# A change to a kernel

A Trainium2 kernel in Tile for eight cores. Each change is traced through the code before it is run; then its result is given, and at the end why.

## The inputs

From the reference program:

~~~python
D_MODEL = 1024
BATCH = 1
SEQ = 256
DEPTH = 2
HEAD_DIM = 64
N_ATTN_HEADS = 8
N_SGU_GROUPS = 8
ATTN_WIDTH = N_ATTN_HEADS * HEAD_DIM
SGU_WIDTH = N_SGU_GROUPS * HEAD_DIM
MIX_WIDTH = ATTN_WIDTH + SGU_WIDTH
IN_COLS = 3 * ATTN_WIDTH + N_ATTN_HEADS + 2 * SGU_WIDTH
Q_BLOCK = 128
CHUNK = 128
D_FF_DENSE = 2816
N_EXPERTS = 8
TOP_K = 2
D_FF_EXPERT = 3584
N_MOD = 6
EPS = 1e-6
N_DENSE = (DEPTH + 1) // 2
N_MOE = DEPTH // 2
kernel_name = "hybrid_fox_sgu_moe_block"
_drawn_inputs = setup_float32
def setup_float32(seed: int = 0) -> dict:
    key = jax.random.key(0)
    ks = jax.random.split(key, 24)
    f32 = jnp.float32
    D = D_MODEL
    def nrm(k, shape, scale):
        return jax.random.normal(k, shape, f32) * scale
    def gain(k, shape):
        return 1.0 + 0.02 * jax.random.normal(k, shape, f32)
    return {
        "x": jax.random.normal(ks[0], (BATCH, SEQ, D), f32),
        "c": jax.random.normal(ks[1], (BATCH, D), f32),
        "w_ada": nrm(ks[2], (DEPTH, D, N_MOD * D), 0.1 * D ** -0.5),
        "b_ada": nrm(ks[3], (DEPTH, N_MOD * D), 0.01),
        "g_pre_mix": gain(ks[4], (DEPTH, D)),
        "g_post_mix": gain(ks[5], (DEPTH, D)),
        "g_pre_ffn": gain(ks[6], (DEPTH, D)),
        "g_post_ffn": gain(ks[7], (DEPTH, D)),
        "w_in": nrm(ks[8], (DEPTH, D, IN_COLS), D ** -0.5),
        "b_forget": jax.random.uniform(ks[9], (DEPTH, N_ATTN_HEADS), f32, 1.0, 5.0),
        "g_v": gain(ks[10], (DEPTH, SGU_WIDTH)),
        "w_spatial": nrm(ks[11], (DEPTH, N_SGU_GROUPS, CHUNK, CHUNK), 0.5 * CHUNK ** -0.5),
        "b_spatial": 1.0 + nrm(ks[12], (DEPTH, N_SGU_GROUPS, CHUNK), 0.1),
        "g_out_attn": gain(ks[13], (DEPTH, ATTN_WIDTH)),
        "g_out_sgu": gain(ks[14], (DEPTH, SGU_WIDTH)),
        "w_out": nrm(ks[15], (DEPTH, MIX_WIDTH, D), MIX_WIDTH ** -0.5),
        "w_gate_up_dense": nrm(ks[16], (N_DENSE, D, 2 * D_FF_DENSE), D ** -0.5),
        "w_down_dense": nrm(ks[17], (N_DENSE, D_FF_DENSE, D), D_FF_DENSE ** -0.5),
        "w_router": nrm(ks[18], (N_MOE, D, N_EXPERTS), D ** -0.5),
        "w_gate_up_exp": nrm(ks[19], (N_MOE, N_EXPERTS, D, 2 * D_FF_EXPERT), D ** -0.5),
        "w_down_exp": nrm(ks[20], (N_MOE, N_EXPERTS, D_FF_EXPERT, D), D_FF_EXPERT ** -0.5),
    }
def setup_float32(seed=0):
    import zlib
    import numpy as np
    out = dict(_drawn_inputs(seed))
    spreads = {}
    factors = {'g_v': 2.96}
    for name, (base, spread) in spreads.items():
        noise = np.random.default_rng([zlib.crc32(name.encode()), seed]).standard_normal(out[name].shape)
        drawn = base * np.exp(spread * noise) if base else spread * noise
        out[name] = __import__('jax').numpy.asarray(drawn.astype(out[name].dtype))
    for name, factor in factors.items():
        out[name] = (out[name] * factor).astype(out[name].dtype)
    return out
def setup_inputs():
    return {k: jnp.asarray(v).astype(jnp.bfloat16) for k, v in setup_float32(0).items()}
~~~

## The kernel

This version passes the check below. Parts that the changes do not touch are left out, as marked.

~~~python
from contextlib import ExitStack
from concourse import mybir, bass
from concourse.masks import make_identity
A = ("core_a", "core_b", "hbm")
BF = mybir.dt.bfloat16
F16 = mybir.dt.float16
F32 = mybir.dt.float32
U32 = mybir.dt.uint32
ACT = mybir.ActivationFunctionType
OP = mybir.AluOpType
AX = mybir.AxisListType
EPS = 1e-6
RG = [list(range(8))]
LNEXP = "natural_log_exp_and_others"
GELU = "gelu_apprx_tanh_and_others"
SILU = "silu_and_others"
GC = 0.044715
GS = 2 * 0.7978845608028654
def input_shard_spec():
    return {
        "b_forget": (None, A),
        "g_v": (None, A),
        "w_spatial": (None, A, None, None),
        "b_spatial": (None, A, None),
        "g_out_attn": (None, A),
        "g_out_sgu": (None, A),
        "w_down_dense": (None, A, None),
        "w_gate_up_exp": (None, "core_a", None, None),
        "w_down_exp": (None, "core_a", ("core_b", "hbm"), None),
    }
def kernel(tc, ins, outs):
# ... lines 32 to 43 left out
    ):
# ... lines 45 to 48 left out
        def psum(shape, dt=F32):
            if front_open:
                return pp.tile(shape, dt, name="ps", tag="ps")
            return psx(shape, dt)
        epst = cp.tile([128, 1], F32, name="epst")
        nc.vector.memset(epst[:], EPS)
        def table(name):
            nc.scalar.preload_act_table_set(name)
        def rsqrt(dst, src, scale):
            nc.scalar.activation(dst, src, ACT.Ln, scale=scale, bias=epst[:])
            nc.scalar.activation(dst, dst, ACT.Exp, scale=-0.5)
        queue = []
        def enqueue(dst, srcv):
            queue.append((dst, srcv))
        def release(n, after=None):
            for _ in range(n):
                if not queue:
                    return
                dst, srcv = queue.pop(0)
                if callable(dst):
                    dst = dst()
                d = nc.sync.dma_start(out=dst, in_=srcv)
                if after is not None:
                    tc.add_manual_dep(d.ins, after.ins.name,
                                      mybir.DependencyInfo(mybir.DependencyClass.Sync, mybir.DependencyReason.DATA))
        def warm(n, after=None):
            for i in range(n):
                mm = nc.tensor.matmul(wps[:], lhsT=wrm[:, 0:128], rhs=wrm[:], start=True, stop=True)
                if i == 0 and after is not None:
                    tc.add_manual_dep(mm.ins, after.ins.name,
                                      mybir.DependencyInfo(mybir.DependencyClass.Sync, mybir.DependencyReason.DATA))
        cstk = wk.tile([8, 128], BF, name="cstk", tag="dq0")
        nc.sync.dma_start(out=cstk[:], in_=ins["c"].rearrange("o (k p) -> (o k) p", p=128))
        xnat = wk.tile([128, 2, 1024], BF, name="xnat", tag="xnat")
        nc.sync.dma_start(out=xnat[:], in_=ins["x"][0].rearrange("(b p) d -> p b d", p=128))
        adasrc = [ins["w_ada"][l].rearrange("(k p) f -> p k f", p=128) for l in range(2)]
        wa0a = wk.tile([128, 8, 256], BF, name="wa0a", tag="ed1")
        nc.sync.dma_start(out=wa0a[:], in_=adasrc[0][:, :, bass.ds(pid * 256, 256)])
        stka = wk.tile([18, 128], BF, name="stka", tag="dq1")
        stk = cp.tile([48, 128], BF, name="stk")
        stkc = wk.tile([4, 128], BF, name="stkc", tag="lg")
        stkb = wk.tile([10, 128], BF, name="stkb", tag="G1")
        PTb = cp.tile([128, 10], F32, name="PTb")
        def b_ada(dst, l, o, st):
            nc.sync.dma_start(out=dst, in_=ins["b_ada"][l][bass.ds(pid * st + o, st)].rearrange("(k p) -> k p", p=128))
        b_ada(stka[0:2, :], 0, 0, 256)
        nc.sync.dma_start(out=stka[2:18, :], in_=ins["g_pre_mix"].rearrange("l (k p) -> (l k) p", p=128))
        def mixer_w(l):
            wn = wk.tile([128, 8, 132], BF, name=f"wn{l}", tag="wn")
            wt = wk.tile([128, 8, 192], BF, name=f"wt{l}", tag="wt")
            wo = wk.tile([128, 1024], BF, name=f"wo{l}", tag="wo")
            s = ins["w_in"][l].rearrange("(k p) f -> p k f", p=128)
            enqueue(wn[:, :, 64:128], s[:, :, bass.ds(pid * 64 + 2056, 64)])
            enqueue(wn[:, :, 128:129], s[:, :, bass.ds(pid + 1536, 1)])
            for dst, o in ((wt[:, :, 0:64], 0), (wt[:, :, 64:128], 1544), (wt[:, :, 128:192], 512), (wn[:, :, 0:64], 1024)):
                enqueue(dst, s[:, :, bass.ds(pid * 64 + o, 64)])
            enqueue(wo[64:128, :], ins["w_out"][l][bass.ds(pid * 64 + 512, 64), :])
            enqueue(wo[0:64, :], ins["w_out"][l][bass.ds(pid * 64, 64), :])
            return wn, wt, wo
        mw = [mixer_w(0), None]
        release(3)
        bfg = cp.tile([128, 2], BF, name="bfg")
        nc.sync.dma_start(out=bfg[:], in_=ins["b_forget"].rearrange("l o -> (l o)").partition_broadcast(128))
        wsp = cp.tile([128, 2, 128], BF, name="wsp")
        nc.sync.dma_start(out=wsp[:], in_=ins["w_spatial"].rearrange("l g t s -> t (l g) s"))
        bsb = cp.tile([128, 2, 128], BF, name="bsb")
        xo_nat = wk.tile([32, 1024], BF, name="xo_nat", tag="xo_nat")
# ... lines 116 to 123 left out
        wa0b = wk.tile([128, 8, 512], BF, name="wa0b", tag="eg0")
        for h in range(2):
            enqueue(wa0b[:, 4 * h:4 * h + 4, :], adasrc[0][:, 4 * h:4 * h + 4, bass.ds(pid * 512 + 2048, 512)])
        wdg = [wk.tile([128, 8, 352], BF, name=f"wdg{w}", tag=("eg1", "ed2")[w]) for w in range(2)]
        gsrc = ins["w_gate_up_dense"][0].rearrange("(k p) f -> p k f", p=128)
        for w in range(2):
            for h in range(w + 1):
                K = slice(4 * h, 4 * h + 4) if w else slice(0, 8)
                enqueue(wdg[w][:, K], gsrc[:, K, bass.ds(pid * 352 + 2816 * w, 352)])
        wdd = wk.tile([128, 3, 1024], BF, name="wdd", tag="oh")
# ... lines 134 to 136 left out
        wa1 = wk.tile([128, 8, 768], BF, name="wa1", tag="eg2")
# ... lines 138 to 140 left out
        wr_b = cp.tile([128, 8, 8], BF, name="wr_b")
        enqueue(wr_b[:], ins["w_router"][0].rearrange("(k p) e -> p k e", p=128))
        FG = ((0, 2), (2, 2), (4, 3))
        ew = {}
        def expert_loads(e, pool):
            s1 = ins["w_gate_up_exp"][0][e].rearrange("(k p) f -> p k f", p=128)
            s2 = ins["w_down_exp"][0][e].rearrange("(c p) d -> p c d", p=128)
            def tiles(g, cn):
                def f():
                    if (e, g) not in ew:
                        ew[e, g] = (pool.tile([128, 8, 2, cn * 128], BF, name=f"eg{g}", tag=f"eg{g}"),
                                    pool.tile([128, cn, 1024], BF, name=f"ed{g}", tag=f"ed{g}"))
                    return ew[e, g]
                return f
            for g, (c0, cn) in enumerate(FG):
                tl = tiles(g, cn)
                for w in range(2):
                    n = 2 if (e, g, w) == (1, 2, 1) else 4
                    for h in range(8 // n):
                        K = slice(n * h, n * h + n)
                        enqueue(lambda tl=tl, w=w, K=K: tl()[0][:, K, w, :],
                                s1[:, K, bass.ds(quarter * 896 + (w * 3584 + c0 * 128), cn * 128)])
                for h in range(2):
                    N = slice(512 * h, 512 * h + 512)
# ... lines 165 to 170 left out
        wrm = cp.tile([128, 512], BF, name="wrm")
        nc.vector.memset(wrm[:], 0.0)
        wps = pw.tile([128, 512], F32, name="wps")
        id32 = cp.tile([128, 128], F32, name="id32")
        make_identity(nc, id32[:])
        idb = cp.tile([128, 128], BF, name="idb")
        nc.vector.tensor_copy(idb[:], id32[:])
        idh = cp.tile([128, 128], F16, name="idh")
        nc.vector.tensor_copy(idh[:], id32[:])
        onesb = cp.tile([128, 128], BF, name="onesb")
        nc.vector.memset(onesb[:], 1.0)
        ones64 = cp.tile([128, 128], BF, name="ones64")
        nc.vector.memset(ones64[:], 1.0 / 64)
        onesh = cp.tile([128, 128], F16, name="onesh")
# ... lines 185 to 188 left out
        csil = cp.tile([128, 8], F32, name="csil")
        nc.scalar.activation(csil[:], pc8[:], ACT.Silu)
        table(LNEXP)
        warm(7)
        chl = cp.tile([128, 8, 2], F16, name="chl")
        nc.vector.tensor_copy(chl[:, :, 0], csil[:])
        nc.vector.tensor_tensor(chl[:, :, 1], csil[:], chl[:, :, 0], op=OP.subtract)
        uo = wk.tile([128, 256], F32, name="uo", tag="t1")
# ... lines 197 to 199 left out
        uoh = cp.tile([128, 256], F16, name="uoh")
        nc.vector.tensor_copy(uoh[:], uo[:])
        cb32 = wk.tile([128, 256], F32, name="cb32", tag="hfa")
# ... lines 203 to 205 left out
        cbb = cp.tile([128, 256], BF, name="cbb")
        nc.vector.tensor_copy(cbb[:], cb32[:])
        iot = wk.tile([128, 256], F32, name="iot", tag="t2")
        nc.gpsimd.iota(iot[:], pattern=[[1, 256]], base=1, channel_multiplier=0, allow_small_or_imprecise_dtypes=True)
        ioth = cp.tile([128, 256], F16, name="ioth")
        nc.vector.tensor_copy(ioth[:], iot[:])
        sv = cp.tile([128, 2, 128], F16, name="sv")
        nc.gpsimd.memset(sv[:, :, 0:64], 0.0)
        shf = cp.tile([32, 224], F16, name="shf")
        nc.vector.memset(shf[:], 0.0)
        nc.vector.tensor_copy(shf[:, 96:128], id32[0:32, 0:32])
        qtab = cp.tile([128, 4], F32, name="qtab")
# ... lines 218 to 220 left out
        qf = cp.tile([128, 2], F32, name="qf")
        ss = wk.tile([128, 2], F32, name="ss")
        xsq = wk.tile([128, 2, 1024], BF, name="xsq", tag="hT")
# ... lines 224 to 226 left out
        xr = wk.tile([128, 2], F32, name="xr")
        rsqrt(xr[:], ss[:], 1.0 / 1024)
        def mod_part(name, w, n, bias, cc, i, ma):
            pm = psum([128, n, 2])
            for j in range(n):
                for k in range(8):
                    nc.tensor.matmul(pm[:, j, :], lhsT=w[:, k, j * 128:(j + 1) * 128], rhs=chl[:, k, :],
                                     start=(k == 0), stop=(k == 7))
            mm = cp.tile([128, n], F32, name=f"mm{name}")
            fin = nc.vector.tensor_reduce(mm[:], pm[:], axis=AX.X, op=OP.add)
            nc.vector.tensor_tensor(mm[:], mm[:], bias() if callable(bias) else bias, op=OP.add)
            inc = cc.remote_dma_broadcast_einops(ma[:], mm[:], remote_sem=cc.sems[i], repeat="R p j -> S p R j")
            return inc, fin
        def phase(*tiles):
            return tc.collective(replica_groups=RG, shared_outs=[t[:] for t in tiles], sems=len(tiles))
        def mixer_tiles():
            return [wk.tile([128, 8, 4], F32, name="stg", tag="stg")] + [
                wk.tile([128, 8, 288], F16, name=f"rc{i}", tag=f"rc{'AS'[i]}") for i in range(2)]
        def affine(name, g, sc):
            t = cp.tile([128, 8], F32, name=name)
            nc.vector.scalar_tensor_tensor(t[:], sc, 1.0, g, op0=OP.add, op1=OP.mult)
            return t[:]
        PTa = cp.tile([128, 18], F32, name="PTa")
        def first_bias():
            pTa = psum([128, 18], BF)
            nc.tensor.transpose(pTa[:], stka[:], idb[0:18, 0:18])
            nc.vector.tensor_copy(PTa[:], pTa[:])
            return PTa[:, 0:2]
        X = cp.tile([128, 8, 32], F32, name="X")
        PTc = cp.tile([128, 4], F32, name="PTc")
        PT = cp.tile([128, 48], F32, name="PT")
        wspT = [cp.tile([128, 128], BF, name=f"wspT{l}") for l in range(2)]
        bfg32 = cp.tile([128, 2], F32, name="bfg32")
        def late_setup():
            pws = psum([128, 2, 128], BF)
            for l in range(2):
                nc.tensor.transpose(pws[:, l, :], wsp[:, l, :], idb[:])
            nc.vector.tensor_scalar(bfg32[:], bfg[:], -1.0, None, op0=OP.mult)
            def dve():
                for l in range(2):
                    nc.vector.tensor_tensor(wspT[l][:], pws[:, l, :], uoh[:, 0:128], op=OP.mult)
            return dve
        def late_params():
            pT = psum([128, 4], BF)
            nc.tensor.transpose(pT[:], stkc[:], idb[0:4, 0:4])
            nc.vector.tensor_copy(PTc[:], pT[:])
        def late_gains():
            pT = psum([128, 48], BF)
            nc.tensor.transpose(pT[:], stk[:], idb[0:48, 0:48])
            nc.vector.tensor_copy(PT[:], pT[:])
        def own_tokens():
            px = psum([128, 8, 32], BF)
            for k in range(8):
                nc.tensor.transpose(px[:, k, :], xo_nat[:, k * 128:(k + 1) * 128], idb[0:32, 0:32])
            nc.vector.tensor_copy(X[:], px[:])
        def gain(which, l):
            return PT[:, 16 * which + 8 * l:16 * which + 8 * l + 8]
        def bc_t(v):
            return v.unsqueeze(2).broadcast_to([128, 8, 32])
        def bc_k(v):
            return v.unsqueeze(1).broadcast_to([128, 8, 32])
        def v8(ap):
            return ap.rearrange("p (k t) -> p k t", k=8)
        def vtk(ap):
            return ap.rearrange("p (t k) -> p k t", k=8)
        HALF = (slice(0, 4), slice(4, 8))
        def half_t(v, h):
            return v[:, HALF[h]].unsqueeze(2).broadcast_to([128, 4, 32])
        def half_k(v):
            return v.unsqueeze(1).broadcast_to([128, 4, 32])
        def rstd(src, tag, nwarm, mid):
            sq = wk.tile([128, 8, 32], BF, name="sq", tag="sq")
            for h in range(2):
                nc.scalar.activation(sq[:, HALF[h]], src[h], ACT.Square)
            mid()
            pr = psum([128, 32])
            for k in range(8):
                nc.tensor.matmul(pr[:], lhsT=onesb[:], rhs=sq[:, k, :], start=(k == 0), stop=(k == 7))
            warm(nwarm)
            r = wk.tile([128, 32], F32, name="rs", tag=tag)
            rsqrt(r[:], pr[:], 1.0 / 1024)
            return half_k(r[:])
        def post(y, G, nwarm=8):
            t1 = wk.tile([128, 8, 32], F32, name="t1", tag="t1")
            def mid():
                for h in range(2):
                    nc.vector.tensor_tensor(t1[:, HALF[h]], y[h], half_t(G, h), op=OP.mult)
            rb = rstd(y, "rpost", nwarm, mid)
            for h in range(2):
                nc.vector.tensor_tensor(t1[:, HALF[h]], t1[:, HALF[h]], rb, op=OP.mult)
            for h in range(2):
                nc.vector.tensor_tensor(X[:, HALF[h]], X[:, HALF[h]], t1[:, HALF[h]], op=OP.add)
        def pre(A_, B_, dst, nwarm=16):
            t2 = wk.tile([128, 8, 32], F32, name="t2", tag="t2")
            def mid():
                for h in range(2):
                    nc.vector.tensor_tensor(t2[:, HALF[h]], X[:, HALF[h]], half_t(A_, h), op=OP.mult)
            rb = rstd([X[:, HALF[h]] for h in range(2)], "rpre", nwarm, mid)
            for h in range(2):
                nc.vector.tensor_tensor(t2[:, HALF[h]], t2[:, HALF[h]], rb, op=OP.mult)
            for h in range(2):
                fin = nc.vector.tensor_tensor(dst[:, HALF[h]], t2[:, HALF[h]], half_t(B_, h), op=OP.add)
            return fin
        def send_h(cc, i, hT, hs):
            inc = cc.remote_dma_broadcast_einops(hT[:], hs[:], remote_sem=cc.sems[i], repeat="R p e -> S p R e")
            cc.wait_inc(cc.sems[i], inc, acquire=[hT[:]])
            return hT[:].rearrange("p r (t k) -> p k (r t)", k=8)
        def h_tile():
            return wk.tile([128, 8, 256], F16, name="hT", tag="hT")
        def reduce_sum(rc):
            py = [psum([128, 128]) for _ in range(2)]
            for h in range(2):
                for r in range(8):
                    nc.tensor.matmul(py[h][:], lhsT=idh[:], rhs=rc[:, r, 128 * h:128 * h + 128], start=(r == 0), stop=(r == 7))
            return [p[:].rearrange("p (k t) -> p k t", k=4) for p in py]
        def evac(k, part, po):
            dst = part[:, :, k * 32:(k + 1) * 32]
            srcv = po[:].rearrange("p (s t) -> p s t", s=8)
            if k in (0, 2, 4, 5, 7):
                return nc.scalar.copy(dst, srcv)
            return nc.vector.tensor_copy(dst, srcv)
        def mixer(l, h, rel, first, between, mid, cc, i0, stg, rcs):
            wn, wt, wo = mw[l]
            Lo, Hi = slice(0, 64), slice(64, 128)
            zb = [psum([128, 68]) for _ in range(2)]
            for k in range(8):
# ... lines 353 to 367 left out
            svn = wk.tile([128, 2, 64], F32, name="svn", tag="svn")
            st = wk.tile([128, 4], F32, name="st", tag="st")
            scr = wk.tile([128, 64], F32, name="scr", tag="scr")
            for b in range(2):
                nc.scalar.activation(svn[:, b, :], zb[b][:, 0:64], ACT.Gelu_apprx_tanh, accum_out=st[:, b:b + 1])
                sq_ = nc.vector.scalar_tensor_tensor(scr[:], svn[:, b, :], 1.0, svn[:, b, :], op0=OP.mult, op1=OP.mult,
                                                     accum_out=st[:, 2 + b:3 + b])
                fin = sq_ if b == 0 else fin
            inc = cc.remote_dma_broadcast_einops(stg[:], st[:], remote_sem=cc.sems[i0], repeat="R p e -> S p R e")
            cc.wait_inc(cc.sems[i0], inc, acquire=[stg[:]])
            release(rel[0], fin)
            fx = wk.tile([128, 2], F32, name="fx", tag="fx")
            for b in range(2):
                nc.vector.tensor_scalar(fx[:, b:b + 1], zb[b][:, 64:65], -1.0, bfg32[:, l:l + 1], op0=OP.mult, op1=OP.add)
            fa = wk.tile([128, 2], F32, name="fa", tag="fa")
            nc.vector.scalar_tensor_tensor(fa[:], fx[:], -1.0, fx[:], op0=OP.mult, op1=OP.min)
            table(LNEXP)
            uu = wk.tile([128, 256], F32, name="uu", tag="uT")
            ua = wk.tile([128, 256], F32, name="ua", tag="y1")
# ... lines 387 to 390 left out
            qT = wk.tile([64, 256], F16, name="qT", tag="qT")
# ... lines 392 to 394 left out
            kT = wk.tile([64, 256], F16, name="kT", tag="kT")
            nc.scalar.copy(kT[:], pkk[:])
            stf = wk.tile([128, 4], F32, name="stf", tag="stf")
            nl = wk.tile([128, 2], F32, name="nl", tag="nl")
            nlh = wk.tile([128, 2], F16, name="nlh", tag="nlh")
            nll = wk.tile([128, 2], F16, name="nll", tag="nll")
            mean = wk.tile([128, 2], F32, name="mean", tag="mean")
            var = wk.tile([128, 2], F32, name="var", tag="var")
# ... lines 403 to 430 left out
            for b in range(2):
                mx.append(wk.tile([128, 1], F32, name="mx", tag=f"mx{b}"))
# ... lines 433 to 441 left out
            for b in range(2):
                n = 128 * (b + 1)
                P.append(wk.tile([128, 256], F16, name="P", tag=f"P{b}"))
                rs.append(wk.tile([128, 1], F32, name="rsum", tag=f"rsum{b}"))
# ... lines 446 to 450 left out
            ms = wk.tile([128, 2, 128], F32, name="ms", tag="ms")
            msf = ms[:].rearrange("p b t -> p (b t)")
            v = wk.tile([128, 2, 64], F16, name="v", tag="v")
            mT = wk.tile([128, 256], F16, name="mT", tag="mT")
            sqm = wk.tile([128, 256], BF, name="sqm", tag="sqm")
            pO = psum([64, 256])
            PTs, pPT = [], []
            for b in range(2):
                nc.vector.reciprocal(rs[b][:], rs[b][:])
                dq = wk.tile([128, 128], F16, name="dq", tag=f"dq{b}")
                nc.vector.tensor_scalar(dq[:], idh[:], rs[b][:], None, op0=OP.mult)
                pPT.append(psum([128, 256]))
                for c in range(b + 1):
                    nc.tensor.matmul(pPT[b][:, c * 128:(c + 1) * 128], lhsT=P[b][:, c * 128:(c + 1) * 128], rhs=dq[:],
# ... lines 465 to 467 left out
            for b in range(2):
                t = wk.tile([128, 256], F16, name="PTs", tag=f"PTs{b}")
                nc.vector.tensor_copy(t[:, 0:(b + 1) * 128], pPT[b][:, 0:(b + 1) * 128])
                PTs.append(t)
            for b in range(2):
                for c in range(b + 1):
# ... lines 474 to 480 left out
            parts = [wk.tile([128, 8, 288], F16, name=f"part{i}", tag=f"part{i}") for i in range(2)]
            def project(i, ks):
                R = (Lo, Hi)[i]
                for k in ks:
                    po = psum([128, 256])
                    nc.tensor.matmul(po[:], lhsT=wo[R, k * 128:(k + 1) * 128], rhs=mT[R, :], start=True, stop=True)
                    evac(k, parts[i], po)
            def project_end(i):
                R = (Lo, Hi)[i]
                po = psum([128, 256])
                nc.tensor.matmul(po[:], lhsT=ones64[R, :], rhs=sqm[R, :], start=True, stop=True)
                fin = nc.vector.tensor_copy(parts[i][:, :, 256:288].bitcast(BF), po[:].rearrange("p (s t) -> p s t", s=8))
                incs.append(cc.remote_dma_broadcast_einops(rcs[i][:], parts[i][:], remote_sem=cc.sems[i0 + 1 + i],
                                                           rearrange="R p S e -> S p R e"))
                return fin
# ... lines 496 to 506 left out
            y = wk.tile([128, 8, 32], F32, name="y", tag="y0")
            y1 = wk.tile([128, 8, 32], F32, name="y", tag="y1")
            for i in range(2):
# ... lines 510 to 514 left out
                rr = wk.tile([128, 32], F32, name="rr", tag=f"rr{i}")
                rsqrt(rr[:], pst[:], 1.0 / 8)
                for h in range(2):
                    H = HALF[h]
# ... lines 519 to 528 left out
        ma = cp.tile([128, 8, 2], F32, name="ma0a")
        mb = cp.tile([128, 8, 4], F32, name="ma0b")
        mt = mixer_tiles()
        with phase(ma, *mt, mb) as cc:
# ... lines 533 to 538 left out
            dg = wk.tile([128, 2, 2, 128], F16, name="dg", tag="part0")
# ... lines 540 to 545 left out
            h0 = wk.tile([128, 8, 256], F16, name="h0", tag="hk")
            A0 = affine("A0", PTa[:, 2:10], ma[:, 8:16])
            for k in range(8):
# ... lines 549 to 553 left out
                if k % 2 == 0:
                    nc.vector.tensor_scalar(h0[:, k, :], pk[:], A0[:, k:k + 1], ma[:, k:k + 1], op0=OP.mult, op1=OP.add)
                else:
                    nc.scalar.activation(h0[:, k, :], pk[:], ACT.Identity, scale=A0[:, k:k + 1], bias=ma[:, k:k + 1])
            def between0(fin):
                late_gains()
                pTb = psum([128, 10], BF)
                nc.tensor.transpose(pTb[:], stkb[:], idb[0:10, 0:10])
                nc.vector.tensor_copy(PTb[:], pTb[:])
                inc, f2 = mod_part("0b", wa0b, 4, PTb[:, 0:4], cc, 4, mb)
                release(11, f2)
                own_tokens()
                nc.vector.tensor_copy(qf[:], qtab[:, bass.ds(vquad * 2, 2)])
                return lambda: cc.wait_inc(cc.sems[4], inc, acquire=[mb[:]])
            mbf = mb[:].rearrange("p r j -> p (r j)")
            def mid0():
                mods["G0"] = affine("G0", gain(0, 0), mbf[:, 0:8])
                mods["Af0"] = affine("Af0", gain(1, 0), mbf[:, 16:24])
                mods["Gf0"] = affine("Gf0", gain(2, 0), mbf[:, 24:32])
# ... lines 573 to 576 left out
        hs = wk.tile([128, 256], F16, name="hs", tag="hs")
        fin = pre(Af0, mb[:, 8:16], vtk(hs[:]))
        hT = h_tile()
        rc = wk.tile([128, 8, 256], F16, name="rc", tag="rcA")
        m1 = cp.tile([128, 8, 6], F32, name="ma1")
        with phase(hT, rc, m1) as cc:
# ... lines 583 to 585 left out
            fa_ = wk.tile([128, 4, 256], F16, name="fact", tag="fact")
            CN = (128, 128, 96)
            for c, cn in enumerate(CN):
                pgu = psum([128, 2, 256])
                for w in range(2):
                    for k in range(8):
                        nc.tensor.matmul(pgu[0:cn, w, :], lhsT=wdg[w][:, k, c * 128:c * 128 + cn],
                                         rhs=hT[:, k, :], start=(k == 0), stop=(k == 7))
                sg = wk.tile([128, 256], F32, name="sg", tag="sg", bufs=2)
                nc.scalar.activation(sg[0:cn, :], pgu[0:cn, 0, :], ACT.Silu)
                nc.vector.tensor_tensor(fa_[0:cn, c, :], sg[0:cn, :], pgu[0:cn, 1, :], op=OP.mult)
            part = wk.tile([128, 8, 256], F16, name="part", tag="part0")
            def down(po, k, c):
                nc.tensor.matmul(po[:], lhsT=wdd[0:CN[c], c, k * 128:(k + 1) * 128], rhs=fa_[0:CN[c], c, :],
                                 start=(c == 0), stop=(c == 2))
            pos = [psum([128, 256]) for _ in range(4)]
            for k in range(4):
                down(pos[k], k, 0)
                down(pos[k], k, 1)
            for k in range(4):
                down(pos[k], k, 2)
                evac(k, part, pos[k])
            for k in range(4, 8):
                po = psum([128, 256])
                for c in range(3):
                    down(po, k, c)
                fin = evac(k, part, po)
            table(LNEXP)
            inc = cc.remote_dma_broadcast_einops(rc[:], part[:], remote_sem=cc.sems[1], rearrange="R p S e -> S p R e")
# ... lines 615 to 619 left out
        py = reduce_sum(rc)
        warm(1)
        m1 = m1[:].rearrange("p r j -> p (r j)")
        A1, G1, Af1, Gf1 = (affine(n + "1", PTa[:, 10:18] if w is None else gain(w, 1), m1[:, o:o + 8])
                            for n, w, o in (("A", None, 8), ("G", 0, 16), ("Af", 1, 32), ("Gf", 2, 40)))
        post(py, Gf0)
        hs = wk.tile([128, 256], F16, name="hs", tag="hs")
        fin = pre(A1, m1[:, 0:8], vtk(hs[:]))
        table(GELU)
        hT1 = h_tile()
        mt = mixer_tiles()
        def between1(fin):
            release(10, fin)
            warm(3)
        with phase(hT1, *mt) as cc:
            hT1 = send_h(cc, 0, hT1, hs)
            release(2, fin)
            y = mixer(1, hT1, (9,), lambda: None, between1, lambda: None, cc, 1, *mt[:1], mt[1:])
        post(y, G1)
        wr = cp.tile([128, 8, 8], F32, name="wr")
        nc.gpsimd.tensor_copy(wr[:], wr_b[:])
        hf = wk.tile([128, 8, 32], F32, name="hfa", tag="hfa")
        fin = pre(Af1, m1[:, 24:32], hf[:], 7)
        hs = wk.tile([128, 256], F16, name="hs", tag="hs")
        nc.scalar.copy(vtk(hs[:])[:, 0:4], hf[:, 0:4])
        nc.vector.tensor_copy(vtk(hs[:])[:, 4:8], hf[:, 4:8])
        front.close()
        front_open.clear()
        ps_u = back.enter_context(tc.psum_pool(name="ps_u", bufs=1))
        ps_x = back.enter_context(tc.psum_pool(name="ps_x", bufs=2))
        pgus = [ps_u.tile([128, 2, 256], F32, name=f"pgu{i}") for i in range(2)]
        acc = [ps_u.tile([128, 512], F32, name=f"acc{i}") for i in range(4)]
        def dummy(n):
            for i in range(n):
                nc.tensor.matmul(pgus[i % 2][:].rearrange("p w n -> p (w n)"), lhsT=wrm[:, 0:128], rhs=wrm[:], start=True, stop=True)
        def psx(shape, dt=F32):
            return ps_x.tile(shape, dt, name="px", tag="px")
        pl = psx([32, 8])
        for k in range(8):
            nc.tensor.matmul(pl[:], lhsT=hf[:, k, :], rhs=wr[:, k, :], start=(k == 0), stop=(k == 7))
        xps = [t[0:32, :] for t in acc[0:2]]
        for k in range(8):
            nc.tensor.transpose(xps[k // 4][:, (k % 4) * 128:(k % 4 + 1) * 128], X[:, k, :], id32[:])
        dummy(3)
        xts = wk.tile([32, 1024], F32, name="xts", tag="hk")
        hTg = h_tile()
        gtg = wk.tile([32, 8, 8], F16, name="gtg")
        ccm = phase(hTg, gtg)
        cc = ccm.__enter__()
        inc = cc.remote_dma_broadcast_einops(hTg[:], hs[:], remote_sem=cc.sems[0], repeat="R p e -> S p R e")
        lg = wk.tile([32, 8], F32, name="lg")
        nc.vector.tensor_copy(lg[:], pl[:])
        tv = wk.tile([32, 8], F32, name="tv")
        ti = wk.tile([32, 8], U32, name="ti")
        nc.vector.max(tv[:], lg[:])
        gw = wk.tile([32, 2], F32, name="gw")
        nc.vector.tensor_tensor(gw[:, 1:2], tv[:, 1:2], tv[:, 0:1], op=OP.subtract)
        nc.scalar.activation(gw[:, 1:2], gw[:, 1:2], ACT.Exp)
        nc.vector.max_index(ti[:], tv[:], lg[:])
        table(SILU)
        tif = wk.tile([32, 8], F32, name="tif")
        nc.vector.tensor_scalar(tif[:], ti[:], 1.0, None, op0=OP.add)
        ga = wk.tile([32, 2, 8], F32, name="ga")
        for i in range(2):
            nc.vector.tensor_scalar(ga[:, i, :], ioth[0:32, 0:8], tif[:, i:i + 1], None, op0=OP.is_equal)
        nc.vector.tensor_scalar(gw[:, 0:1], gw[:, 1:2], 1.0, None, op0=OP.add)
        release(1, fin)
        fin = nc.vector.reciprocal(gw[:, 0:1], gw[:, 0:1])
        nc.vector.scalar_tensor_tensor(ga[:, 0, :], ga[:, 1, :], gw[:, 1:2], ga[:, 0, :], op0=OP.mult, op1=OP.add)
        gt = wk.tile([32, 8], F16, name="gt")
        nc.vector.tensor_scalar(gt[:], ga[:, 0, :], gw[:, 0:1], None, op0=OP.mult)
        inc1 = cc.remote_dma_broadcast_einops(gtg[:], gt[:], remote_sem=cc.sems[1], repeat="R p e -> S p R e")
        release(99, fin)
        shq = [wk.tile([32, 224], F16, name=f"shq{i}", tag=f"P{i}") for i in range(2)]
        for i in range(2):
            nc.vector.tensor_scalar(shq[i][:], shf[:], qf[0:32, i:i + 1], None, op0=OP.mult)
        cc.wait_inc(cc.sems[0], inc, acquire=[hTg[:]])
        cc.wait_inc(cc.sems[1], inc1, acquire=[gtg[:]])
        ccm.__exit__(None, None, None)
        hTg = hTg[:].rearrange("p r (t k) -> p k (r t)", k=8)
        hnat = wk.tile([128, 2, 1024], F16, name="hnat", tag="xnat")
        pg = acc[2][:, 0:8].rearrange("p (b e) -> p b e", b=2)
        phs = [psx([128, 512], F16)[:] for _ in range(2)] + [t[:].rearrange("p w n -> p (w n)").bitcast(F16)[:, 0:512] for t in pgus]
        for i in range(4):
            b, h = i // 2, i % 2
            for k in range(4):
                nc.tensor.transpose(phs[i][:, k * 128:(k + 1) * 128], hTg[:, 4 * h + k, b * 128:(b + 1) * 128], idh[:])
            (nc.scalar.copy, nc.vector.tensor_copy)[h](hnat[:, b, 512 * h:512 * h + 512], phs[i])
        for c in range(2):
            for i in range(8):
                nc.tensor.matmul(pg[:, c, :], lhsT=shq[i % 2][:, 96 - 32 * (i // 2):224 - 32 * (i // 2)],
                                 rhs=gtg[:, 4 * c + i // 2, 4 * (i % 2):4 * (i % 2) + 4], start=(i == 0), stop=(i == 7))
        mkh = wk.tile([128, 2, 4], F16, name="mkh")
        nc.vector.tensor_scalar(mkh[:], pg[:], 0.0, None, op0=OP.is_gt)
        for i in range(2):
            nc.scalar.copy(xts[:, 512 * i:512 * i + 512], xps[i])
        pc = acc[3][:, 0:12].rearrange("p (i e) -> p i e", i=3)
        nc.tensor.matmul(pc[:, 2, :], lhsT=onesh[:], rhs=mkh[:, 0, :], start=True, stop=False)
        nc.tensor.matmul(pc[:, 2, :], lhsT=onesh[:], rhs=mkh[:, 1, :], start=False, stop=True)
        nc.tensor.matmul(pc[:, 0, :], lhsT=uoh[:, 0:128], rhs=mkh[:, 0, :], start=True, stop=True)
        nc.tensor.matmul(pc[:, 1, :], lhsT=onesh[:], rhs=mkh[:, 0, :], start=True, stop=False)
        nc.tensor.matmul(pc[:, 1, :], lhsT=uoh[:, 0:128], rhs=mkh[:, 1, :], start=False, stop=True)
        dummy(3)
        cnti = wk.tile([1, 4], I32, name="cnti")
        sl = wk.tile([128, 2, 4], F32, name="sl")
        nc.vector.tensor_scalar(cnti[:], pc[0:1, 2, :], 1.0, None, op0=OP.max)
        nc.vector.tensor_tensor(sl[:], pc[:, 0:2, :], mkh[:], op=OP.mult)
        ohs = {}
        og = [wk.tile([128, 2, 256], F16, name=f"og{e}", tag=t) for e, t in enumerate(("hfa", "ms", "t1", "t2"))]
        def one_hot(e):
            ohs[e] = wk.tile([128, 2, 256], BF, name="oh", tag=("uT", "y1")[e % 2])
            for b in range(2):
                nc.vector.tensor_scalar(ohs[e][:, b, :], ioth[:], sl[:, b, e:e + 1], None, op0=OP.is_equal)
        one_hot(0)
        gq = wk.tile([128, 2, 4], F32, name="gq")
        nc.vector.tensor_copy(gq[:], pg[:])
        for e in range(4):
            for b in range(2):
                nc.gpsimd.tensor_scalar(og[e][:, b, :], ioth[:], sl[:, b, e:e + 1], gq[:, b, e:e + 1],
                                        op0=OP.is_equal, op1=OP.mult)
        yT = wk.tile([128, 8, 256], F16, name="yT", tag="oh")
        nc.gpsimd.memset(yT[:], 0.0)
        y2 = wk.tile([128, 2, 1024], F16, name="ye2", tag="hT")
        yev = [[wk.tile([128, 1024], F16, name=f"ye{e}{w}", tag=t)[:] for w, t in enumerate(tags)]
               for e, tags in enumerate((("wn", "wo"), ("wt", "xo_nat")))] + [[y2[:, 0], y2[:, 1]]]
        yev.append(yev[0])
        for e in range(3):
            nc.gpsimd.memset(yev[e][1], 0.0)
        wtok, wtr, wsc, wdve, wdov, wact = ([None] * 4 for _ in range(6))
        nval = {}
        def setreg(eng, i, v):
            r = eng.shape_register(i)
            eng.move_shape([r], [[(1, v)]])
            return r
        def width(reg, e, eng):
            nval[eng, e] = eng.value_load(cnti[0:1, e:e + 1], min_val=1, max_val=256)
            reg[e] = setreg(eng, e, nval[eng, e])
        def over(reg, e, eng, full, i):
            reg[e] = setreg(eng, i + e, eng.snap((nval[eng, e] - 1) // 128) * (full - 1) + 1)
        xe = {}
        def gather(e, q):
            if q == 0:
                xe[e] = wk.tile([128, 8, 256], BF, name=f"xe{e}", tag=("part1", "rcS")[e % 2])
            pe_ = psx([128, 2, 256]) if e or q < 2 else acc[q][:].rearrange("p (j n) -> p j n", j=2)
            for j in range(2):
                k = 2 * q + j
                for b in range(2):
                    nc.tensor.matmul(pe_[:, j, :].shape_from_register(wtok[e]), lhsT=hnat[:, b, k * 128:(k + 1) * 128],
                                     rhs=ohs[e][:, b, :].shape_from_register(wtok[e]), start=(b == 0), stop=(b == 1))
            for j in range(2):
                if q % 2 == 0:
                    nc.vector.tensor_copy(xe[e][:, 2 * q + j, :].shape_from_register(wdve[e]),
                                          pe_[:, j, :].shape_from_register(wdve[e]))
                else:
                    nc.scalar.activation(xe[e][:, 2 * q + j, :].shape_from_register(wact[e]),
                                         pe_[:, j, :].shape_from_register(wact[e]), ACT.Copy)
        G = [wk.tile([128, 4, 256], (F16, BF)[w], name=f"G{w}", tag=("fact", "G1")[w]) for w in range(2)]
        def scatter_table(e):
            pG = psx([128, 2, 2, 128], F16)
            for w in range(2):
                for b in range(2):
                    nc.tensor.transpose(pG[:, w, b, :], og[e][:, b, w * 128:(w + 1) * 128], idh[:])
            for w in range(2):
                nc.vector.tensor_copy(G[w][:, e].rearrange("p (b t) -> p b t", b=2), pG[:, w])
        parts = [wk.tile([128, 8, 256], F16, name=f"part{i}", tag=f"part{i}") for i in range(1)]
        def accum(k):
            return acc[k // 2][:, (k % 2) * 256:(k % 2 + 1) * 256]
        def scatter_sum(es, po, k):
            K = slice(k * 128, (k + 1) * 128)
            for e in es:
                nc.tensor.matmul(po, lhsT=yev[e][0][:, K], rhs=G[0][:, e, :], start=(e == es[0]), stop=(e == es[-1]))
            for e in es:
                nc.tensor.matmul(po.shape_from_register(wsc[e]), lhsT=yev[e][1][:, K],
                                 rhs=G[1][:, e, :].shape_from_register(wsc[e]), start=False, stop=True,
                                 skip_group_check=True)
        def scatter(es, part, ks):
            for k in ks:
                po = psx([128, 256])[:] if k % 3 < 2 else pgus[1][:, 0, :]
                scatter_sum(es, po, k)
                dst = part[:, :, k * 32:(k + 1) * 32]
                srcv = po.rearrange("p (s t) -> p s t", s=8)
                if k in (1, 3, 6):
                    nc.vector.tensor_copy(dst, srcv)
                else:
                    nc.scalar.copy(dst, srcv)
        width(wtok, 0, nc.tensor)
        width(wdve, 0, nc.vector)
        width(wact, 0, nc.scalar)
        for q in range(4):
            gather(0, q)
        one_hot(1)
        def outputs_t(e):
            for k in range(8):
                if k % 4 < 2:
                    nc.vector.tensor_copy(yT[:, k, :].shape_from_register(wdve[e]), accum(k).shape_from_register(wdve[e]))
                else:
                    nc.scalar.activation(yT[:, k, :].shape_from_register(wact[e]), accum(k).shape_from_register(wact[e]), ACT.Copy)
        def bank(e, h):
            return pgus[h][:].rearrange("p w n -> p (w n)") if e == 3 else psx([128, 512])[:]
        def outputs(e):
            for h in range(2):
                pt = psx([128, 512], F16)
                for j in range(4):
                    nc.tensor.transpose(pt[:, j * 128:(j + 1) * 128], yT[:, 4 * h + j, 0:128], idh[:])
                (nc.vector.tensor_copy, nc.scalar.copy)[h](yev[e][0][:, h * 512:(h + 1) * 512], pt[:])
        def outputs_over(e):
            for h in range(2):
                pt = bank(e, h)
                for j in range(4):
                    nc.tensor.matmul(pt[:, j * 128:(j + 1) * 128].shape_from_register(wtr[e]), lhsT=yT[:, 4 * h + j, 128:256],
                                     rhs=idb[:].shape_from_register(wtr[e]), start=True, stop=True)
                nc.vector.tensor_copy(yev[e][1][:, h * 512:(h + 1) * 512].shape_from_register(wdov[e]),
                                      pt.shape_from_register(wdov[e]))
        pend = []
        def flush():
            e, c, ac, t2, cl = pend.pop(0)
            for k in range(8):
                nc.tensor.matmul(accum(k).shape_from_register(wtok[e]), lhsT=t2[:, cl, k * 128:(k + 1) * 128],
                                 rhs=ac[:].shape_from_register(wtok[e]), start=(c == 0 and k % 2 == 0), stop=(c == 6),
                                 skip_group_check=True)
            return e if c == 6 else None
        for e in range(4):
            for g, (c0, cn) in enumerate(FG):
                t1, t2 = ew[e, g]
                for cl in range(cn):
                    c = c0 + cl
                    pgu = pgus[(7 * e + c) % 2]
                    for w in range(2):
                        for k in range(8):
                            nc.tensor.matmul(pgu[:, w, :].shape_from_register(wtok[e]), lhsT=t1[:, k, w, cl * 128:(cl + 1) * 128],
                                             rhs=xe[e][:, k, :].shape_from_register(wtok[e]), start=(k == 0), stop=(k == 7))
                    done = flush() if len(pend) > 1 and (e, c) != (3, 6) else None
                    if c == 6 and 0 < e < 3:
                        outputs_over(e - 1)
                    if c == 3 and e == 3:
                        outputs_over(2)
                    sg = wk.tile([128, 256], F32, name="sg", tag="sg", bufs=2)
                    nc.scalar.activation(sg[:], pgu[:, 0, :], ACT.Silu)
                    if done is not None:
                        outputs_t(done)
                    ac = wk.tile([128, 256], BF, name="ac", tag="ac", bufs=3)
                    nc.vector.tensor_tensor(ac[:], sg[:], pgu[:, 1, :], op=OP.mult)
                    pend.append((e, c, ac, t2, cl))
                    if c == 0 and e < 3:
                        width(wact, e + 1, nc.scalar)
                    if c == 1:
                        over(wdov, e, nc.vector, 512, 4)
                        if e < 3:
                            width(wdve, e + 1, nc.vector)
                    if c == 0 and e < 3:
                        width(wtok, e + 1, nc.tensor)
                    if c == 2:
                        over(wtr, e, nc.tensor, 128, 4)
                    if c == 4:
                        over(wsc, e, nc.tensor, 256, 8)
                    if e < 3:
                        if 1 <= c < 5:
                            gather(e + 1, c - 1)
                        if c == 3 and e < 2:
                            one_hot(e + 2)
                        if c == 5 and e > 0:
                            outputs(e - 1)
                    else:
                        if c == 2:
                            outputs(2)
                        if c in (3, 6):
                            scatter((0, 1, 2), parts[0], {3: range(7), 6: (7,)}[c])
                    if c == 0 and e > 0:
                        scatter_table(e - 1)
                    if c == 1 and e == 3:
                        scatter_table(e)
        rcs = [wk.tile([128, 8, 256], F16, name="rc0", tag="rcA")]
        rch = wk.tile([128, 2, 8, 128], F16, name="rch", tag="xnat")
        ccm = tc.collective(replica_groups=RG, shared_outs=[rcs[0][:], rch[:, 0], rch[:, 1]], sems=3)
        cc = ccm.__enter__()
        inc = cc.remote_dma_broadcast_einops(rcs[0][:], parts[0][:], remote_sem=cc.sems[0], rearrange="R p S e -> S p R e")
        flush()
        flush()
        outputs_t(flush())
        outputs(3)
        outputs_over(3)
        ph = wk.tile([128, 2, 8, 128], F16, name="ph", tag="part1")
        inch = []
        for h in range(2):
            for j in range(2):
                i = 2 * h + j
                for k in (2 * i, 2 * i + 1):
                    scatter_sum((3,), accum(k), k)
                dst = ph[:, h, :, 64 * j:64 * j + 64].rearrange("p s (w t) -> p w s t", w=2)
                srcv = acc[i][:].rearrange("p (w s t) -> p w s t", w=2, s=8)
                if j == 0:
                    nc.scalar.copy(dst, srcv)
                else:
                    nc.vector.tensor_copy(dst, srcv)
            inch.append(cc.remote_dma_broadcast_einops(rch[:, h], ph[:, h], remote_sem=cc.sems[1 + h], rearrange="R p S e -> S p R e"))
        table(LNEXP)
        cc.wait_inc(cc.sems[0], inc, acquire=[rcs[0][:]])
        py = [psx([128, 4, 32]) for _ in range(2)]
        for h in range(2):
            for r in range(8):
                nc.tensor.matmul(py[h][:], lhsT=idh[:],
                                 rhs=rcs[0][:, r, 128 * h:128 * h + 128].rearrange("p (k t) -> p k t", k=4),
                                 start=(r == 0), stop=(r == 7))
        sq = wk.tile([128, 2, 4, 32], BF, name="sq", tag="sq")
        yg = wk.tile([128, 2, 4, 32], F16, name="yg", tag="t2")
        for h in range(2):
            cc.wait_inc(cc.sems[1 + h], inch[h], acquire=[rch[:, h]])
            for r in range(8):
                nc.tensor.matmul(py[h][:], lhsT=idh[:], rhs=rch[:, h, r, :].rearrange("p (k t) -> p k t", k=4),
                                 start=False, stop=(r == 7), skip_group_check=True)
            nc.scalar.activation(sq[:, h], py[h][:], ACT.Square)
            nc.vector.tensor_tensor(yg[:, h], py[h][:], Gf1[:, 4 * h:4 * h + 4].unsqueeze(2).broadcast_to([128, 4, 32]), op=OP.mult)
        ccm.__exit__(None, None, None)
        sq = sq[:].rearrange("p w k t -> p (w k) t")
        yg = yg[:].rearrange("p w k t -> p (w k) t")
        pr = acc[0][0:32, 0:1]
        for k in range(8):
            nc.tensor.matmul(pr, lhsT=sq[:, k, :], rhs=onesb[:, 0:1], start=(k == 0), stop=(k == 7))
        yn = [t[0:32, :] for t in acc[2:4]]
        for k in range(8):
            nc.tensor.matmul(yn[k // 4][:, (k % 4) * 128:(k % 4 + 1) * 128], lhsT=yg[:, k, :], rhs=idh[:], start=True, stop=True)
        rt = wk.tile([32, 1], F32, name="rt")
        nc.scalar.activation(rt[:], pr, ACT.Ln, scale=1.0 / 1024, bias=epst[0:32, :])
        nc.scalar.activation(rt[:], rt[:], ACT.Exp, scale=-0.5)
        on = wk.tile([32, 1024], BF, name="on", tag="G1")
        cuts = ((0, 128), (128, 448), (448, 768), (768, 1024))
        oa = [wk.tile([32, 8, o1 - o0], BF, name=f"oa{i}", tag=t) for i, ((o0, o1), t) in enumerate(zip(cuts, ("hT", "eg1", "eg0", "rcS")))]
        oh_ = out[0].rearrange("(r p) d -> p r d", p=32)
        with phase(*oa) as cc:
            incs = []
            for i, (o0, o1) in enumerate(cuts):
                for n in range(2):
                    c0, c1 = max(o0, 512 * n), min(o1, 512 * n + 512)
                    if c0 < c1:
                        nc.vector.scalar_tensor_tensor(on[:, c0:c1], yn[n][:, c0 - 512 * n:c1 - 512 * n], rt[:], xts[:, c0:c1],
                                                       op0=OP.mult, op1=OP.add)
                incs.append(cc.remote_dma_broadcast_einops(oa[i][:], on[:, o0:o1], remote_sem=cc.sems[i], repeat="R p e -> S p R e"))
            for i, (o0, o1) in enumerate(cuts):
                cc.wait_inc(cc.sems[i], incs[i], acquire=[oa[i][:]])
                (nc.sync, nc.scalar)[i % 2].dma_start(out=oh_[:, :, o0:o1], in_=oa[i][:])
~~~

## The check

Each version is built for the chip and then run in the instruction-level simulator with its race detector on. The run must end, and the outputs must be finite and agree with the reference within bounds. A version can fail by a data race, a semaphore race, a deadlock, NaN or inf, wrong values, a read of memory that it has not written, or a refusal by the build. The simulator fills memory that was never written with NaN and refuses most reads of bytes that still belong to an earlier tile. Tile gives a tile its slot at its first write; tiles of one tag take their slots in the order in which the code first writes them, while other ready work may be reordered; a deadlock over slots is found when the kernel is built. The race detector takes semaphore waits and drains, with what follows from them, as order. Queue order serves between TensorE's matmuls and transposes, except in the row-tile case below; on another engine it does not order a compute instruction's write after an earlier compute instruction's read, whatever the distance. It also counts as data races, when nothing orders them, two engines on one PSUM bank and 32-partition quadrant, reads included; two matmuls from different row tiles of one tiling mode into one bank and quadrant; and two Pool instructions in which different Q7 cores both read or both write the same 16 partitions, the cores being counted from each operand's start partition. A wait on an engine's compute instruction covers its earlier compute instructions. Most reads of SBUF or PSUM bytes last written under another tensor's name are refused, padding included.

## Change 1, to the kernel above

~~~diff
--- before.py
+++ after.py
@@ -784,24 +784,33 @@
         parts = [wk.tile([128, 8, 256], F16, name=f"part{i}", tag=f"part{i}") for i in range(1)]
         def accum(k):
             return acc[k // 2][:, (k % 2) * 256:(k % 2 + 1) * 256]
-        def scatter_sum(es, po, k):
+        def scatter_full(es, po, k):
             K = slice(k * 128, (k + 1) * 128)
             for e in es:
                 nc.tensor.matmul(po, lhsT=yev[e][0][:, K], rhs=G[0][:, e, :], start=(e == es[0]), stop=(e == es[-1]))
+        def scatter_over(es, po, k):
+            K = slice(k * 128, (k + 1) * 128)
             for e in es:
                 nc.tensor.matmul(po.shape_from_register(wsc[e]), lhsT=yev[e][1][:, K],
                                  rhs=G[1][:, e, :].shape_from_register(wsc[e]), start=False, stop=True,
                                  skip_group_check=True)
         def scatter(es, part, ks):
-            for k in ks:
-                po = psx([128, 256])[:] if k % 3 < 2 else pgus[1][:, 0, :]
-                scatter_sum(es, po, k)
+            pos = []
+            def finish():
+                k, po = pos.pop(0)
+                scatter_over(es, po, k)
                 dst = part[:, :, k * 32:(k + 1) * 32]
                 srcv = po.rearrange("p (s t) -> p s t", s=8)
                 if k in (1, 3, 6):
                     nc.vector.tensor_copy(dst, srcv)
                 else:
                     nc.scalar.copy(dst, srcv)
+            for k in ks:
+                pos.append((k, pgus[1][:, 0, :] if k % 3 == 1 else psx([128, 256])[:]))
+                scatter_full(es, pos[-1][1], k)
+                if len(pos) > 1:
+                    finish()
+            finish()
         width(wtok, 0, nc.tensor)
         width(wdve, 0, nc.vector)
         width(wact, 0, nc.scalar)
@@ -815,7 +824,9 @@
                 else:
                     nc.scalar.activation(yT[:, k, :].shape_from_register(wact[e]), accum(k).shape_from_register(wact[e]), ACT.Copy)
         def bank(e, h):
-            return pgus[h][:].rearrange("p w n -> p (w n)") if e == 3 else psx([128, 512])[:]
+            if e == 3 or (e == 2 and h == 0):
+                return pgus[1 - h if e == 2 else h][:].rearrange("p w n -> p (w n)")
+            return psx([128, 512])[:]
         def outputs(e):
             for h in range(2):
                 pt = psx([128, 512], F16)
@@ -854,7 +865,7 @@
                     if c == 3 and e == 3:
                         outputs_over(2)
                     sg = wk.tile([128, 256], F32, name="sg", tag="sg", bufs=2)
-                    nc.scalar.activation(sg[:], pgu[:, 0, :], ACT.Silu)
+                    nc.scalar.activation(sg[:].shape_from_register(wact[e]), pgu[:, 0, :].shape_from_register(wact[e]), ACT.Silu)
                     if done is not None:
                         outputs_t(done)
                     ac = wk.tile([128, 256], BF, name="ac", tag="ac", bufs=3)
@@ -886,7 +897,7 @@
                             scatter((0, 1, 2), parts[0], {3: range(7), 6: (7,)}[c])
                     if c == 0 and e > 0:
                         scatter_table(e - 1)
-                    if c == 1 and e == 3:
+                    if c == 5 and e == 3:
                         scatter_table(e)
         rcs = [wk.tile([128, 8, 256], F16, name="rc0", tag="rcA")]
         rch = wk.tile([128, 2, 8, 128], F16, name="rch", tag="xnat")
@@ -904,7 +915,8 @@
             for j in range(2):
                 i = 2 * h + j
                 for k in (2 * i, 2 * i + 1):
-                    scatter_sum((3,), accum(k), k)
+                    scatter_full((3,), accum(k), k)
+                    scatter_over((3,), accum(k), k)
                 dst = ph[:, h, :, 64 * j:64 * j + 64].rearrange("p s (w t) -> p w s t", w=2)
                 srcv = acc[i][:].rearrange("p (w s t) -> p w s t", w=2, s=8)
                 if j == 0:
~~~

### Trace

1. The hunks in the diff's order.
 - `scatter_sum` is split into `scatter_full` (G[0], whole 256 columns) and `scatter_over` (G[1], width `wsc[e]`). Matmul operands are the same.
 - `scatter` is software-pipelined: full of k+1 is issued before over of k. It touches the two `px` slots and `pgus[1]`, the latter now for k%3==1 instead of k%3==2.
 - `bank`: for e==2, h==0 it now returns `pgus[1]`; for e==3 it is unchanged.
 - `Silu`: output `sg` and input `pgu[:, 0, :]` are now both limited to `wact[e]`.
 - `scatter_table(3)` moves from c==1 to c==5 of expert 3.
 - The final combine calls the two halves in turn.

2. Split and final combine. For `(3,)` the order is full then over on `accum(k)`, exactly the removed body. In `scatter`, the over matmuls use `start=False` onto a bank whose bits were set by the full ones. Does the interleaved full of another k clear those bits? Its `start` clears only its own bank. Neighbouring k take different banks: k=0 px, 1 `pgus[1]`, 2 px, 3 px (the other slot), 4 `pgus[1]`, 5 px, 6 px. No two groups that are open together share a bank, so the sums survive.

3. Slots of `px` (bufs=2). First trips: k=0 takes a slot, k=1 takes `pgus[1]`, then finish(0) evacuates slot one. Middle: k=2 takes a slot and finish(1) runs; k=3 takes a slot while k=2 is open, giving two open tiles, then finish(2). Last: k=5 and k=6 are both px, again two open, then finish(5), finish(6). k=3 needs k=0's slot or one older, which finish(0) has already drained in program order. Never three open, so no slot cycle arises here.

4. `pgus[1]` inside expert 3. `pgu = pgus[(7*e+c)%2]`, with 7*3=21: c=2 is 23, bank 1; c=3 is 24, bank 0; c=4 is 25, bank 1; c=6 is 27, bank 1. At c=3 `outputs_over(2)` writes `bank(2,0)` = `pgus[1 - 0]` = `pgus[1]`. The gate/up reader of that bank, c=2's `tensor_tensor`, precedes it in program order, and Tile tracks same-tile accesses between engines. Is it read beyond what is written? `outputs_over` writes with `wtr[2]` per 128 columns and reads with `wdov[2]`, from 1 or 512 columns; both registers are set for e=2 at c=1 and c=2. The same tile was earlier written whole by `dummy(3)`, so these bytes belong to `pgus[1]` in either case. The scatter at c=3 then uses `pgus[1]` for k=1 and 4, before c=4's matmuls. At c=6, k=7 is 7%3==1, so `pgus[1]`; it is issued after c=6's `tensor_tensor` on that bank. No collision appears, since Tile serialises engine pairs on a bank.

5. `scatter_table(3)` at c=5. It writes `G[0][:, 3]` and `G[1][:, 3]` through a `psx` tile. The earlier scatter at c=3 uses es=(0,1,2) only, as does c=6; the reader of slice 3 is the final combine after the loop. `og[3]` and `idh` are long since written. The move closes.

6. The Silu hunk. The lines are now
 `sg = wk.tile([128, 256], F32, name="sg", tag="sg", bufs=2)`
 `nc.scalar.activation(sg[:].shape_from_register(wact[e]), pgu[:, 0, :].shape_from_register(wact[e]), ACT.Silu)`
 and, unchanged, `nc.vector.tensor_tensor(ac[:], sg[:], pgu[:, 1, :], op=OP.mult)`.
 Is `wact[e]` set by then? `width(wact, 0, nc.scalar)` precedes the loop, and `width(wact, e + 1, nc.scalar)` at c==0 comes after that trip's Silu and sets a separate array entry `wact[e+1]`. For `outputs_t(done)` at the next expert's c=1, the done expert's own entry is still used. The register itself is good, and the scalar engine owns it.

7. How much of `sg` is written? The count is `cnti`, clamped to at least 1, with `min_val=1, max_val=256`. 256 tokens with two of eight experts each give 512 assignments, about 64 per expert on average. Filling 256 would need every token to select that expert; all four local experts at 256 would need 1024 assignments, above the 512 that exist. So at least two of this core's four experts have a width below 256, and on ordinary drawn data the first one does too. With a width of, say, 64, Silu writes columns 0..63 of the new tile.

8. How much is read? `sg[:]` in the `tensor_tensor` is the whole [128, 256], as is its output `ac[:]`. Columns 64..255 of this `sg` tile have no writer: there is no memset of `sg`, and a fresh `wk.tile` is taken each trip. Who last wrote those bytes? The tag `sg` has two slots, and the dense layer's three tiles wrote `sg[0:cn, :]` over all 256 columns, with cn 128, 128, 96. So trip (e=0, c=0) reads the tail of a slot whose bytes were written by an earlier `sg` tile. Each new tile is a new tensor, even with the same name in the source.

9. Does the downstream width excuse it? `flush` reads `ac[:].shape_from_register(wtok[e])`, so the surplus columns of `ac` never reach a result. Values would therefore come out right, but the vector instruction itself performs the read of the stale bytes, and the check refuses that. The other operand, `pgu[:, 1, :]`, is also read whole, yet that tile persists and was filled by `dummy(3)` under its own name; `sg` lacks such a fill. Compare `yT` and `yev[e][1]`: both are partly written through registers, and both are given `nc.gpsimd.memset(..., 0.0)` before being read whole.

10. Could the build stop it earlier? Register-shaped output on a ScalarE activation already occurs in `gather` with a PSUM source and SBUF destination, and the new one has that same form. Nothing in the printed hunks overgrows SBUF, as no tile was added. `expert_loads` is partly left out, but the diff does not touch it.

11. Weighing. Scatter pipelining, the bank move and the table move close. The one fault is the full-width read of `sg` after a register-width write, met at the first gate/up chunk of the first expert whose count is below 256, on every schedule. The forecast is a refused read of bytes that the current tile has not written, before any output comparison; NaN would not be the first report because the tail belongs to an earlier tile.

Verdict before the run: it reads memory that it has not written, or goes out of bounds (chance of passing: 4 in 100).

### Result

The version read memory that it had not written, or went out of bounds.

~~~text
concourse.bass_interp.WorkerFailure: Worker process crashed during simulation: 1 (exit code 1), 2 (exit code 1), 3 (exit code 1), 4 (exit code 1), 5 (exit code 1), 6 (exit code 1), 7 (exit code 1), 8 (exit code 1)
Worker 1 raised RuntimeError: Attempt to read data for sbuf tensor sg_1761 (id: 240) accessed memory that's potentially conflicting with
- sg_848 (line 594, id: 124)
(The other workers' errors are in this exception's `raised`, and on stderr.)
~~~

## Trying a fix

Steps 7 to 9 found it: the refused reader's tile sg_1761 is an expert loop `sg`; sg_848, with line 594, is the slot's earlier owner, likely a dense-layer `sg`. A repair must give the columns beyond `wact[e]` a writer under the tile's own name.

~~~diff
--- before.py
+++ after.py
@@ -843,4 +843,7 @@
                                       pt.shape_from_register(wdov[e]))
         pend = []
+        sgs = [wk.tile([128, 256], F32, name=f"sge{i}", tag="sg", bufs=2) for i in range(2)]
+        for t in sgs:
+            nc.gpsimd.memset(t[:], 0.0)
         def flush():
             e, c, ac, t2, cl = pend.pop(0)
@@ -865,5 +868,5 @@
                     if c == 3 and e == 3:
                         outputs_over(2)
-                    sg = wk.tile([128, 256], F32, name="sg", tag="sg", bufs=2)
+                    sg = sgs[(7 * e + c) % 2]
                     nc.scalar.activation(sg[:].shape_from_register(wact[e]), pgu[:, 0, :].shape_from_register(wact[e]), ACT.Silu)
                     if done is not None:
~~~

Two persistent tiles fill the same two slots, so no space is added. Each is zeroed whole, so the full `tensor_tensor` reads only own, finite bytes, while the narrow Silu stays. Tile orders each Silu behind the product two chunks earlier, as slot reuse did. No new instruction form appears. What remains is a fault in the scatter pipelining or the bank move that the first refusal hid; the trace found none. Chance of passing: 87 in 100.

The patched version passed the check.

The run confirms that the zeroed tiles end the refusal and that nothing behind it fails; the patched version was not run on a chip. The patch cures the fault and keeps the narrow `Silu` and the other hunks, giving up only the fresh tile per trip and adding two `memset`s. The "likely" can be dropped: counted from the marks of left-out lines, line 594 is the dense layer's `sg = wk.tile(...)`. "A repair must give the columns beyond `wact[e]` a writer" is too strong: by the code, limiting the `tensor_tensor` to `wdve[e]` would also remove the read (not run).

## Why change 1 failed

The rule is in the statement of the check: most reads of bytes last written under another tensor's name are refused.

Before the change, the full-width `nc.scalar.activation(sg[:], pgu[:, 0, :], ACT.Silu)` wrote every byte of `sg` that the product reads. Its wide source was safe because the `pgus` tiles persist and `dummy(3)` filled them.

On a chip only the checker objects, by the code: `flush` reads `ac[:].shape_from_register(wtok[e])`, the same count from `cnti`, so the surplus columns of `ac` reach no result (not run).

The trace in hindsight. The forecast before the first run was right. Step 8 decided it, together with the full read of `sg[:]` quoted in step 6.

Recounted, these hold: 512 assignments, 64 on average, and at least two of four local experts below 256 (step 7); banks 23, 24, 25 and 27 modulo 2 (step 4).

The message also bears out step 7's "on ordinary drawn data the first one does too". By the printed code the tag `sg` has two slots, and had expert 0's width been 256, its tiles would have written both whole, so that no later tile could find bytes of a dense-layer `sg` there. The patched version shows that the scatter pipelining, the bank move and the table move run clean together in the simulator.

To carry over. When a change narrows an instruction's output by a shape register, check each later reader of that tile: where one still reads the full tile and the tile is new each trip with no fill, the tail is another tile's bytes or was never written, and the check refuses most such reads even if the result never uses them.
